# A change to a kernel

A Trainium2 kernel in raw Bass for eight cores. Each change is traced through the code before it is run; then its result is given, and at the end why.

## The reference

~~~python
import jax, jax.numpy as jnp
from jax import lax
import numpy as np
D_MODEL = 4096
BATCH = 4
SEQ = 2048
DEPTH = 1
MIX_WIDTH = D_MODEL
HEAD_DIM = 128
CONV_WIDTH = MIX_WIDTH // 2
GMLP_WIDTH = MIX_WIDTH - CONV_WIDTH
CONV_GROUPS = CONV_WIDTH // HEAD_DIM
GMLP_HEADS = GMLP_WIDTH // HEAD_DIM
CONV_K = 3
CHUNK = 128
D_FF = 4 * D_MODEL
IN_PROJ_WIDTH = 3 * CONV_WIDTH + 2 * GMLP_WIDTH
EPS = 1e-5
kernel_name = "hybrid_shortconv_gmlp_block"
def rmsnorm(x, g):
    xf = x.astype(jnp.float32)
    inv = lax.rsqrt(jnp.mean(xf * xf, axis=-1, keepdims=True) + EPS)
    return (xf * inv * g.astype(jnp.float32)).astype(x.dtype)
def short_conv_mixer(b_gate, c_gate, h_in, conv_w):
    h = c_gate * h_in
    S = h.shape[1]
    hp = jnp.pad(h, ((0, 0), (CONV_K - 1, 0), (0, 0)))
    y = conv_w[0] * hp[:, 0:S]
    for k in range(1, CONV_K):
        y = y + conv_w[k] * hp[:, k:k + S]
    return b_gate * y
def chunked_spatial_gating(u, v, spatial_w, spatial_b):
    bsz, S, _ = v.shape
    n_chunks = S // CHUNK
    causal = jnp.tril(jnp.ones((CHUNK, CHUNK), dtype=bool))
    w = jnp.where(causal[None], spatial_w, jnp.zeros((), spatial_w.dtype))
    vc = v.reshape(bsz, n_chunks, CHUNK, GMLP_HEADS, HEAD_DIM)
    s = jnp.einsum('hts,bcshd->bcthd', w, vc) + spatial_b.T[None, None, :, :, None]
    return u * s.reshape(bsz, S, GMLP_WIDTH)
def setup_inputs(seed: int = 0) -> dict:
    key = jax.random.key(seed)
    ks = jax.random.split(key, 13)
    f32 = jnp.float32
    x = jax.random.normal(ks[0], (BATCH, SEQ, D_MODEL), f32)
    mix_norm_g = 1.0 + 0.02 * jax.random.normal(ks[1], (DEPTH, D_MODEL), f32)
    w_in = jax.random.normal(ks[2], (DEPTH, D_MODEL, IN_PROJ_WIDTH), f32) * D_MODEL ** -0.5
    conv_w = jax.random.normal(ks[3], (DEPTH, CONV_K, CONV_WIDTH), f32) * CONV_K ** -0.5
    spatial_w = jax.random.normal(ks[4], (DEPTH, GMLP_HEADS, CHUNK, CHUNK), f32) * (0.5 * CHUNK ** -0.5)
    spatial_b = 1.0 + 0.02 * jax.random.normal(ks[5], (DEPTH, GMLP_HEADS, CHUNK), f32)
    conv_out_norm_g = 1.0 + 0.02 * jax.random.normal(ks[6], (DEPTH, CONV_WIDTH), f32)
    gmlp_out_norm_g = 1.0 + 0.02 * jax.random.normal(ks[7], (DEPTH, GMLP_WIDTH), f32)
    w_out = jax.random.normal(ks[8], (DEPTH, MIX_WIDTH, D_MODEL), f32) * MIX_WIDTH ** -0.5
    mlp_norm_g = 1.0 + 0.02 * jax.random.normal(ks[9], (DEPTH, D_MODEL), f32)
    w_up = jax.random.normal(ks[10], (DEPTH, D_MODEL, D_FF), f32) * D_MODEL ** -0.5
    w_down = jax.random.normal(ks[11], (DEPTH, D_FF, D_MODEL), f32) * D_FF ** -0.5
    final_norm_g = 1.0 + 0.02 * jax.random.normal(ks[12], (D_MODEL,), f32)
    return {"x": x, "mix_norm_g": mix_norm_g, "w_in": w_in, "conv_w": conv_w,
            "spatial_w": spatial_w, "spatial_b": spatial_b,
            "conv_out_norm_g": conv_out_norm_g, "gmlp_out_norm_g": gmlp_out_norm_g,
            "w_out": w_out, "mlp_norm_g": mlp_norm_g, "w_up": w_up, "w_down": w_down,
            "final_norm_g": final_norm_g}
def reference(x, mix_norm_g, w_in, conv_w, spatial_w, spatial_b, conv_out_norm_g,
              gmlp_out_norm_g, w_out, mlp_norm_g, w_up, w_down, final_norm_g):
    split_points = [CONV_WIDTH, 2 * CONV_WIDTH, 3 * CONV_WIDTH, 3 * CONV_WIDTH + GMLP_WIDTH]
    h = x
    for l in range(DEPTH):
        xn = rmsnorm(h, mix_norm_g[l])
        proj = jnp.einsum('bsd,de->bse', xn, w_in[l])
        b_gate, c_gate, h_in, u, v = jnp.split(proj, split_points, axis=-1)
        y_a = short_conv_mixer(b_gate, c_gate, h_in, conv_w[l])
        y_b = chunked_spatial_gating(jax.nn.gelu(u), jax.nn.gelu(v),
                                     spatial_w[l], spatial_b[l])
        y = jnp.concatenate([rmsnorm(y_a, conv_out_norm_g[l]),
                             rmsnorm(y_b, gmlp_out_norm_g[l])], axis=-1)
        h = h + jnp.einsum('bse,ed->bsd', y, w_out[l])
        xn = rmsnorm(h, mlp_norm_g[l])
        a = jnp.square(jax.nn.relu(jnp.einsum('bsd,df->bsf', xn, w_up[l])))
        h = h + jnp.einsum('bsf,fd->bsd', a, w_down[l])
    return rmsnorm(h, final_norm_g)
~~~

## The kernel

This version passes the check below. Parts that the changes do not touch are left out, as marked.

~~~python
import numpy as np
from contextlib import ExitStack
import concourse.bass as bass
import concourse.mybir as mybir
from concourse.bass_utils import run_bass_kernel_spmd
F32 = mybir.dt.float32
BF16 = mybir.dt.bfloat16
AF = mybir.ActivationFunctionType
ALU = mybir.AluOpType
AX = mybir.AxisListType
D = 4096
TOKC = 1024
H = 512
KC = 32
CW = 2048
DFF = 16384
EPS = 1e-5
NTT = 8
NW = 6
PB = 8192
class Tok:
    __slots__ = ("sem", "val")
    def __init__(self, sem, val):
        self.sem = sem
        self.val = val
class Buf:
    def __init__(self, name):
        self.name = name
        self.w = {}
        self.r = {}
        self.al = []
class Mem:
    def __init__(self):
        self.all = []
    def buf(self, name, lay, off, size):
        b = Buf(name)
        for lay2, o2, s2, b2 in self.all:
            if lay2 != lay and o2 < off + size and off < o2 + s2:
                b.al.append(b2)
                b2.al.append(b)
        self.all.append((lay, off, size, b))
        return b
class DmaSem:
    def __init__(self, sem):
        self.sem = sem
        self.val = 0
class Prog:
    def __init__(self, nc, es):
        self.nc = nc
        self.q = {e: [] for e in ("pe", "act", "dve", "pool", "sp")}
        self.sems = {}
        for e in ("pe", "act", "dve", "pool"):
            self.sems[e] = es.enter_context(nc.semaphore("c_" + e))
        self.cnt = {e: 0 for e in self.sems}
        self.waited = {}
    def wait(self, eng, tok):
        key = (eng, id(tok.sem))
        if self.waited.get(key, 0) >= tok.val:
            return
        self.waited[key] = tok.val
        sem, val = tok.sem, tok.val
        self.q[eng].append(lambda e: e.wait_ge(sem, val))
    def deps(self, eng, reads, writes, parts):
        need = {}
        def add(d):
            for k, t in d.items():
                if k not in need or need[k].val < t.val:
                    need[k] = t
# ... lines 69 to 77 left out
        for t in need.values():
            self.wait(eng, t)
    def commit(self, tok, reads, writes, parts):
        k = id(tok.sem)
        for b in reads:
            b.r[k] = tok
        for b in writes:
            b.w = {k: tok}
            b.r = {}
        for b in parts:
            b.w[k] = tok
    def op(self, eng, fn, reads=(), writes=(), parts=()):
        self.deps(eng, reads, writes, parts)
        self.cnt[eng] += 1
        sem = self.sems[eng]
        tok = Tok(sem, self.cnt[eng])
        self.q[eng].append(lambda e: fn(e).then_inc(sem, 1))
        self.commit(tok, reads, writes, parts)
        return tok
    def pe(self, fns, reads=(), writes=(), parts=()):
        self.deps("pe", reads, writes, parts)
        self.cnt["pe"] += 1
        sem = self.sems["pe"]
        tok = Tok(sem, self.cnt["pe"])
        for f in fns[:-1]:
            self.q["pe"].append(f)
        last = fns[-1]
        self.q["pe"].append(lambda e: last(e).then_inc(sem, 1))
        self.commit(tok, reads, writes, parts)
        return tok
    def dma(self, eng, dsem, fn, reads=(), writes=(), parts=()):
        self.deps(eng, reads, writes, parts)
        dsem.val += 16
        sem = dsem.sem
        tok = Tok(sem, dsem.val)
        self.q[eng].append(lambda e: fn(e).then_inc(sem, 16))
        self.commit(tok, reads, writes, parts)
        return tok
def build_nc():
    nc = bass.Bass("TRN2", target_bir_lowering=False)
    dt_in = lambda n, s: nc.dram_tensor(n, s, F32, kind="ExternalInput").ap()
# ... lines 119 to 128 left out
    sp_w = dt_in("sp_w", [16, 128, 128])
# ... lines 130 to 132 left out
    out = nc.dram_tensor("out", [TOKC, D], F32, kind="ExternalOutput").ap()
    h_d = nc.dram_tensor("h_d", [TOKC, D], F32, kind="Internal").ap()
    f_d = nc.dram_tensor("f_d", [TOKC, 2048], F32, kind="Internal").ap()
    a_d = nc.dram_tensor("a_d", [128, 128, TOKC], BF16, kind="Internal").ap()
    with ExitStack() as es:
        sb = lambda n, s, d: es.enter_context(nc.sbuf_tensor(n, s, d))
        X = sb("X", [128, KC * 514 + KC * 512], BF16)
        Y = sb("Y", [128, 16384], F32)
        WS = sb("WS", [128, NW * 4096], BF16)
        TMP = sb("TMP", [128, 6160], F32)
        WmT = sb("WmT", [128, 16 * 128], BF16)
        ident_f = sb("ident_f", [128, 128], F32)
        ident_b = sb("ident_b", [128, 128], BF16)
        ones_f = sb("ones_f", [128, 128], F32)
        biasr = sb("biasr", [128, 2 * 128], F32)
        convw = sb("convw", [128, 48], F32)
        gab = sb("gab", [128, 32], F32)
# ... lines 150 to 153 left out
        inv = sb("inv", [128, 48], F32)
        pst = [es.enter_context(nc.psum_tensor("ps%d" % i, [128, 512], F32)) for i in range(8)]
        P = Prog(nc, es)
        nsem = {"n": 0}
        def newsem():
            nsem["n"] += 1
            return DmaSem(es.enter_context(nc.semaphore("d%d" % nsem["n"])))
        XBO = KC * 514 * 2
        xv = [X[:, 0:KC * 514].rearrange("p (c t) -> p c t", t=514),
              X[:, KC * 514:].rearrange("p (c t) -> p c t", t=512)]
        MX, MY, MW, MT = Mem(), Mem(), Mem(), Mem()
        def xtok(half, kc, t0, n):
            o = (2 if half == 0 else 0) + t0
            return xv[half][:, kc, o:o + n]
        def yf(off, n):
            return Y[:, off // 4:off // 4 + n]
        def yb16(off, n):
            return Y[:, off // 4:off // 4 + n // 2].bitcast(BF16)
        def tf(off, n):
            return TMP[:, off // 4:off // 4 + n]
        def tb16(off, n):
            return TMP[:, off // 4:off // 4 + n // 2].bitcast(BF16)
        def wsf(off, n):
            return WS[:, off // 2:off // 2 + 2 * n].bitcast(F32)
        B_x1 = [MX.buf("x1_%d" % t, "x1", 0 if t < 4 else XBO, XBO if t < 4 else 32768) for t in range(NTT)]
        B_x1h = MX.buf("x1h", "x1", 0, XBO)
        B_x2 = [[MX.buf("x2_%d_%d" % (h, d), "x2", 0 if h == 0 else XBO, XBO if h == 0 else 32768)
                 for d in range(8)] for h in range(2)]
        B_acc = [[MX.buf("acc%d_%d" % (t, c), "acc", t * 8192 + c * 2048, 2048) for c in range(4)] for t in range(NTT)]
        acc = X[:, 0:32768].bitcast(F32).rearrange("p (t d) -> p t d", d=2048)
# ... lines 184 to 190 left out
        B_const = Buf("const")
        B_cw, B_gab, B_wm = Buf("cw"), Buf("gab"), Buf("wm")
        B_hs = [Buf("hs%d" % j) for j in range(16)]
        B_hd = [[Buf("hd%d_%d" % (t, c)) for c in range(8)] for t in range(NTT)]
        B_ad = [Buf("ad%d" % i) for i in range(8)]
        B_fd = [Buf("fd%d" % t) for t in range(NTT)]
        bk = {"n": 0}
        def bank():
            i = bk["n"] % 8
            bk["n"] += 1
            return pst[i], B_ps[i]
        conv_seq = [(j, 0) for j in range(4)] + [(j, 1) for j in range(4)] + [(j, None) for j in range(4, 16)]
        pieces = []
        for j, _ in conv_seq:
            pieces += [w_in[3 * j + k] for k in range(3)]
        for vb in range(4):
# ... lines 207 to 211 left out
        ws = {"issued": 0, "used": 0}
        def wissue(k=1):
            for _ in range(k):
                n = ws["issued"]
                if n >= len(pieces):
                    return
                ws["issued"] += 1
                s = n % NW
                src, dst = pieces[n], wslot[s]
                P.dma("pool", s_w[s], lambda e, src=src, dst=dst: e.dma_start(out=dst, in_=src), writes=[B_w[s]])
        def piece():
            n = ws["used"]
            assert n < ws["issued"]
            ws["used"] += 1
            return wslot[n % NW], B_w[n % NW]
        deferred = []
        def defer(n, fn):
            deferred.append([n, fn])
        def tick():
            ready = []
            for it in deferred:
                it[0] -= 1
            for it in list(deferred):
                if it[0] <= 0:
                    deferred.remove(it)
                    ready.append(it[1])
            for f in ready:
                f()
        def flush():
            while deferred:
                tick()
        grow = Y[0:2, 4096:8192]
        gbc = yf(16384, 4096)
        B_grow = MY.buf("grow", "grow", 16384, 16384)
        B_gbc = MY.buf("gbc", "pro", 16384, 16384)
        B_gbc.al.remove(B_grow)
        B_grow.al.remove(B_gbc)
        spw_f, spw_b = yf(0, 2048), yb16(8192, 2048)
        B_spw = MY.buf("spw", "pro", 0, 12288)
        par = yf(12288, 512)
        B_par = MY.buf("par", "pro", 12288, 2048)
        xst = [yf(32768, 4096), yf(49152, 4096),
               X[:, XBO // 2:XBO // 2 + 8192].bitcast(F32), X[:, XBO // 2 + 8192:XBO // 2 + 16384].bitcast(F32)]
        B_xst = [MY.buf("xs0", "pro", 32768, 16384), MY.buf("xs1", "pro", 49152, 16384),
                 MX.buf("xs2", "pro", XBO, 16384), MX.buf("xs3", "pro", XBO + 16384, 16384)]
        xslot = [0, 1, 2, 3, 0, 1, 0, 1]
        xn, junk = tb16(0, 4096), tb16(8192, 1024)
        B_xn, B_junk = MT.buf("xn", "pro", 0, 8192), MT.buf("junk", "pro", 8192, 2048)
        hst, hxn = wsf(4 * PB, 4096)[0:2, :], WS[0:2, 3 * 4096:4 * 4096]
        B_hst = MW.buf("hst", "pro", 4 * PB, 2 * PB)
        B_hxn = MW.buf("hxn", "pro", 3 * PB, PB)
        s_xs = [newsem() for _ in range(4)]
        s_one = [newsem() for _ in range(8)]
        P.dma("sp", s_one[0], lambda e: e.dma_start(out=hst, in_=xh), writes=[B_hst])
        P.dma("sp", s_one[1], lambda e: e.dma_start(out=grow, in_=mix_g.partition_broadcast(2)), writes=[B_grow])
        def xload(t):
            s = xslot[t]
            P.dma("sp", s_xs[s], lambda e, t=t, s=s: e.dma_start(out=xst[s], in_=x[t * 128:(t + 1) * 128, :]),
                  writes=[B_xst[s]])
        for t in range(4):
            xload(t)
        P.dma("act", s_one[2], lambda e: e.dma_start(out=par[0:48, 0:128],
                                                     in_=conv_w.rearrange("k (j p) -> (k j) p", p=128)), parts=[B_par])
        P.dma("act", s_one[3], lambda e: e.dma_start(out=par[0:16, 128:256],
                                                     in_=ga_d.rearrange("(j p) -> j p", p=128)), parts=[B_par])
        P.dma("act", s_one[4], lambda e: e.dma_start(out=par[0:16, 256:384],
                                                     in_=gb_d.rearrange("(j p) -> j p", p=128)), parts=[B_par])
        P.dma("act", s_one[5], lambda e: e.dma_start(out=spw_f.rearrange("p (h s) -> p h s", s=128),
                                                     in_=sp_w.rearrange("h t s -> t h s")), writes=[B_spw])
        P.op("dve", lambda e: e.memset(ones_f[:], 1.0), parts=[B_const])
        t_id = P.op("dve", lambda e: e.memset(ident_f[:], 0.0), parts=[B_const])
        P.op("pool", lambda e: e.affine_select(out=ident_f[:], in_=ident_f[:], pattern=[[-1, 128]],
                                               compare_op=ALU.not_equal, fill=1.0, base=0,
                                               channel_multiplier=1), writes=[B_const])
        P.op("dve", lambda e: e.tensor_copy(out=ident_b[:], in_=ident_f[:]), writes=[B_const])
        B_inv = Buf("inv")
        B_stx = [Buf("stx%d" % t) for t in range(9)]
        B_ix = [Buf("ix%d" % t) for t in range(9)]
        def x_stats(src, bsrc, t, n=128):
            for k in range(4):
                P.op("act", lambda e, k=k: e.activation(
                    out=junk[0:n, :], in_=src[0:n, k * 1024:(k + 1) * 1024], func=AF.Square,
                    accum_out=stx[0:n, t * 4 + k:t * 4 + k + 1]),
                    reads=[bsrc], writes=[B_junk], parts=[B_stx[t]])
            P.op("dve", lambda e: e.reduce_sum(out=inv[0:n, t:t + 1], in_=stx[0:n, t * 4:t * 4 + 4], axis=AX.X),
                 reads=[B_stx[t]], writes=[B_ix[t]])
            P.op("act", lambda e: e.activation(out=inv[0:n, t:t + 1], in_=inv[0:n, t:t + 1], func=AF.Sqrt,
                                               scale=1.0 / D, bias=EPS), reads=[B_ix[t]], writes=[B_ix[t]])
            P.op("dve", lambda e: e.reciprocal(out=inv[0:n, t:t + 1], in_=inv[0:n, t:t + 1]),
                 reads=[B_ix[t]], writes=[B_ix[t]])
        x_stats(hst, B_hst, 8, n=2)
        P.op("dve", lambda e: e.scalar_tensor_tensor(out=hxn, in0=hst, scalar=inv[0:2, 8:9], in1=grow,
                                                     op0=ALU.mult, op1=ALU.mult),
             reads=[B_hst, B_ix[8], B_grow], writes=[B_hxn])
        for k in range(8):
            b, bb = bank()
            P.pe([lambda e, b=b, k=k: e.matmul(b[:], lhsT=ones_f[0:1, :], rhs=grow[0:1, k * 512:(k + 1) * 512],
                                               start=True, stop=True)], reads=[B_grow, B_const], writes=[bb])
            P.op("act", lambda e, b=b, k=k: e.copy(out=gbc[:, k * 512:(k + 1) * 512], in_=b[:]),
                 reads=[bb], parts=[B_gbc, B_grow])
        b, bb = bank()
        fns = []
        hb16 = b[:].bitcast(BF16)
        for c in range(KC):
            fns.append(lambda e, c=c, hb16=hb16: e.transpose(out=hb16[:, c * 2:(c + 1) * 2],
                                                             in_=hxn[:, c * 128:(c + 1) * 128],
                                                             identity=ident_b[0:2, 0:2]))
        P.pe(fns, reads=[B_hxn, B_const], writes=[bb])
        P.op("dve", lambda e, hb16=hb16: e.tensor_copy(out=xv[0][:, :, 0:2],
                                                       in_=hb16[:, 0:64].rearrange("p (c t) -> p c t", t=2)),
             reads=[bb], writes=[B_x1h])
        b, bb = bank()
        P.pe([lambda e, b=b: e.transpose(out=b[:, 0:48], in_=par[0:48, 0:128], identity=ident_f[0:48, 0:48]),
              lambda e, b=b: e.transpose(out=b[:, 48:64], in_=par[0:16, 128:256], identity=ident_f[0:16, 0:16]),
              lambda e, b=b: e.transpose(out=b[:, 64:80], in_=par[0:16, 256:384], identity=ident_f[0:16, 0:16])],
             reads=[B_par, B_const], writes=[bb])
        P.op("dve", lambda e, b=b: e.tensor_copy(out=convw[:], in_=b[:, 0:48]), reads=[bb], writes=[B_cw])
        P.op("dve", lambda e, b=b: e.tensor_copy(out=gab[:], in_=b[:, 48:80]), reads=[bb], writes=[B_gab])
        def x_norm(t):
            src, bsrc = xst[xslot[t]], B_xst[xslot[t]]
            x_stats(src, bsrc, t)
            P.op("dve", lambda e: e.scalar_tensor_tensor(out=xn, in0=src, scalar=inv[:, t:t + 1], in1=gbc,
                                                         op0=ALU.mult, op1=ALU.mult),
                 reads=[bsrc, B_ix[t], B_gbc], writes=[B_xn])
        def x_turn(t):
            half, t0 = t // 4, (t % 4) * 128
            for f in range(4):
                b, bb = bank()
                b16 = b[:].bitcast(BF16)
                fns = []
                for i in range(8):
                    c = f * 8 + i
                    fns.append(lambda e, i=i, c=c, b16=b16: e.transpose(
                        out=b16[:, i * 128:(i + 1) * 128], in_=xn[:, c * 128:(c + 1) * 128], identity=ident_b[:]))
                P.pe(fns, reads=[B_xn, B_const], writes=[bb])
                o = (2 if half == 0 else 0) + t0
                dst = xv[half][:, f * 8:(f + 1) * 8, o:o + 128]
                srcp = b16.rearrange("p (c t) -> p c t", t=128)
                if f % 2 == 1:
                    P.op("act", lambda e, dst=dst, srcp=srcp: e.copy(out=dst, in_=srcp), reads=[bb], parts=[B_x1[t]])
                else:
                    P.op("dve", lambda e, dst=dst, srcp=srcp: e.tensor_copy(out=dst, in_=srcp),
                         reads=[bb], parts=[B_x1[t]])
        P.wait("pool", Tok(s_xs[2].sem, 16))
        for t in range(4):
            x_norm(t)
            x_turn(t)
            if t == 0:
                wissue(NW)
            if t < 2:
                xload(4 + t)
        def spatial_weights():
            P.op("pool", lambda e: e.affine_select(out=spw_f.rearrange("p (h s) -> p h s", s=128),
                                                   in_=spw_f.rearrange("p (h s) -> p h s", s=128),
                                                   pattern=[[0, 16], [-1, 128]], compare_op=ALU.is_ge,
                                                   fill=0.0, base=0, channel_multiplier=1), writes=[B_spw])
            P.op("dve", lambda e: e.tensor_copy(out=spw_b, in_=spw_f), reads=[B_spw], writes=[B_spw])
            for hf_ in range(2):
                b, bb = bank()
                b16 = b[:].bitcast(BF16)
                fns = []
                for i in range(8):
                    h = hf_ * 8 + i
                    fns.append(lambda e, i=i, h=h, b16=b16: e.transpose(
                        out=b16[:, i * 128:(i + 1) * 128], in_=spw_b[:, h * 128:(h + 1) * 128], identity=ident_b[:]))
                P.pe(fns, reads=[B_spw, B_const], writes=[bb])
                P.op("dve", lambda e, hf_=hf_, b16=b16: e.tensor_copy(
                    out=WmT[:, hf_ * 1024:(hf_ + 1) * 1024], in_=b16), reads=[bb], parts=[B_wm])
        spatial_weights()
        CO = 10240
        hfv = [tf(CO + i * 2056, 514) for i in range(2)]
        B_hf = [MT.buf("hf%d" % i, "conv", CO + i * 2056, 2056) for i in range(2)]
        t1 = [tf(CO + 4112 + i * 2048, 512) for i in range(2)]
        B_t1 = [MT.buf("t1_%d" % i, "conv", CO + 4112 + i * 2048, 2048) for i in range(2)]
        sq = tf(CO + 8208, 512)
        B_sq = MT.buf("sq", "conv", CO + 8208, 2048)
        SA = CO + 10256
        ssa = [tf(SA + i * 2048, 512) for i in range(2)]
# ... lines 390 to 392 left out
        def proj_group(wv, bw, half):
            b, bb = bank()
            fns = []
            for kc in range(KC):
                fns.append(lambda e, kc=kc, b=b: e.matmul(
                    b[:], lhsT=wv[:, kc * 128:(kc + 1) * 128], rhs=xtok(half, kc, 0, H),
                    start=(kc == 0), stop=(kc == KC - 1)))
            P.pe(fns, reads=[bw] + B_x1[half * 4:half * 4 + 4], writes=[bb])
            return b, bb
        def halo_group(wv, bw):
            b, bb = bank()
            fns = []
            for kc in range(KC):
                fns.append(lambda e, kc=kc, b=b: e.matmul(
                    b[:, 0:2], lhsT=wv[:, kc * 128:(kc + 1) * 128], rhs=xv[0][:, kc, 0:2],
                    start=(kc == 0), stop=(kc == KC - 1)))
            P.pe(fns, reads=[bw, B_x1h], writes=[bb])
            return b, bb
        def conv_c(j, half, wv, bw):
            b, bb = proj_group(wv, bw, half)
            P.op("act", lambda e: e.copy(out=hfv[half][:, 2:514], in_=b[:]), reads=[bb], writes=[B_hf[half]])
            if half == 0:
                b2, bb2 = halo_group(wv, bw)
                P.op("act", lambda e: e.copy(out=hfv[0][:, 0:2], in_=b2[:, 0:2]), reads=[bb2], parts=[B_hf[0]])
# ... lines 417 to 438 left out
        def conv_b(j, half, wv, bw):
            b, bb = proj_group(wv, bw, half)
            tv, bt = t1[half], B_t1[half]
            P.op("dve", lambda e: e.tensor_tensor(out=tv, in0=b[:], in1=tv, op=ALU.mult), reads=[bb], writes=[bt])
            P.op("act", lambda e: e.activation(out=yT[:, j, half * H:(half + 1) * H], in_=tv, func=AF.Copy,
                                               scale=gab[:, j:j + 1]), reads=[bt, B_gab], writes=[B_y[j][half]])
            P.op("act", lambda e: e.activation(out=sq, in_=tv, func=AF.Square), reads=[bt], writes=[B_sq])
            P.op("dve", lambda e: e.tensor_tensor(out=ssa[half], in0=ssa[half], in1=sq, op=ALU.add),
                 reads=[B_sq], writes=[B_ssa[half]])
        pro = [lambda: x_norm(4), lambda: x_turn(4), lambda: (xload(6), x_norm(5)), lambda: x_turn(5),
               lambda: (xload(7), x_norm(6)), lambda: x_turn(6), lambda: x_norm(7), lambda: x_turn(7)]
        for j, hsel in conv_seq:
            for fn in (conv_c, conv_h, conv_b):
                wv, bw = piece()
                for half in ((0, 1) if hsel is None else (hsel,)):
                    fn(j, half, wv, bw)
                    if pro:
                        pro.pop(0)()
                    tick()
                wissue()
        gv = tb16(0, 4096).rearrange("p (c n) -> p c n", n=512)
        B_gv = MT.buf("gv", "gm", 0, 8192)
        tbv = [tf(8192 + i * 2048, 512) for i in range(2)]
        B_tb = [MT.buf("tb%d" % i, "gm", 8192 + i * 2048, 2048) for i in range(2)]
        gu = [tf(12288 + i * 2048, 512) for i in range(2)]
        B_gu = [MT.buf("gu%d" % i, "gm", 12288 + i * 2048, 2048) for i in range(2)]
# ... lines 465 to 469 left out
        def bias_load(hd):
            s = hd % 2
            P.dma("sp", s_bias[s], lambda e: e.dma_start(out=biasr[:, s * 128:(s + 1) * 128],
                                                         in_=sp_b[hd].partition_broadcast(128)), writes=[B_bias[s]])
# ... lines 474 to 477 left out
        B_ia, B_ib = Buf("ia"), Buf("ib")
        def inv_tok(ss, bss, col, bout):
            b, bb = bank()
            fns = []
# ... lines 482 to 548 left out
        NU = 8
# ... lines 550 to 557 left out
        B_sth = [Buf("sth%d" % t) for t in range(NTT)]
        def un_load(dc, t):
            P.dma("sp", s_un[t], lambda e: e.dma_start(out=un[t], in_=x[t * 128:(t + 1) * 128,
                                                                      dc * 512:(dc + 1) * 512]), writes=[B_un[t]])
        def g2_load(dc):
            P.dma("sp", s_g2[dc % 2], lambda e: e.dma_start(
                out=g2[dc % 2], in_=mlp_g[dc * 512:(dc + 1) * 512].partition_broadcast(128)), writes=[B_g2[dc % 2]])
        def turn2(dc, t, xi):
            b, bb = bank()
            b16 = b[:].bitcast(BF16)
            fns = []
            for i in range(4):
                fns.append(lambda e, i=i: e.transpose(out=b16[:, i * 128:(i + 1) * 128],
                                                      in_=xb[xi][:, i * 128:(i + 1) * 128], identity=ident_b[:]))
            P.pe(fns, reads=[B_xb[xi], B_const], writes=[bb])
            half = t // 4
            o = (2 if half == 0 else 0) + (t % 4) * 128
            P.op("dve", lambda e: e.tensor_copy(out=xv[half][:, dc * 4:dc * 4 + 4, o:o + 128],
                                                in_=b16[:, 0:512].rearrange("p (c t) -> p c t", t=128)),
                 reads=[bb], parts=[B_x2[half][dc]])
# ... lines 578 to 580 left out
        for dc in range(8):
            for half in range(2):
                wp = [piece() for _ in range(2)]
                for t in range(NTT):
# ... lines 585 to 598 left out
                    if half == 1:
# ... lines 600 to 603 left out
                        bj, bbj = bank()
                        P.op("act", lambda e, t=t, dc=dc, bj=bj: e.activation(
                            out=bj[:], in_=un[t], func=AF.Square, accum_out=sth[:, t * 8 + dc:t * 8 + dc + 1]),
                            reads=[B_un[t]], writes=[bbj], parts=[B_sth[t]])
                        P.dma("sp", s_un[t], lambda e, t=t, dc=dc: e.dma_start(
                            out=h_d[t * 128:(t + 1) * 128, dc * 512:(dc + 1) * 512], in_=un[t]),
                            reads=[B_un[t]], writes=[B_hd[t][dc]])
                        if dc + 1 < 8:
                            un_load(dc + 1, t)
                        defer(1, lambda dc=dc, t=t, xi=xi: turn2(dc, t, xi))
                wissue(2)
                if half == 0 and dc + 1 < 8:
                    g2_load(dc + 1)
        flush()
        B_i2 = Buf("i2")
        P.op("dve", lambda e: e.tensor_reduce(out=inv[:, 32:40], in_=sth[:].rearrange("p (t c) -> p t c", c=8),
                                              axis=AX.X, op=ALU.add), reads=B_sth, writes=[B_i2])
        P.op("dve", lambda e: e.tensor_scalar(out=inv[:, 32:40], in0=inv[:, 32:40], scalar1=1.0 / D, scalar2=EPS,
                                              op0=ALU.mult, op1=ALU.add), reads=[B_i2], writes=[B_i2])
        P.op("dve", lambda e: e.reciprocal(out=inv[:, 32:40], in_=inv[:, 32:40]), reads=[B_i2], writes=[B_i2])
        NA = 6
# ... lines 625 to 631 left out
        def ab_load(kb):
            s = abn["n"] % 2
            abn["n"] += 1
            P.dma("sp", s_ab[s], lambda e: e.dma_start(
                out=ab[s], in_=a_d[kb * 16:(kb + 1) * 16].rearrange("c p t -> p c t")),
                reads=[B_ad[kb]], writes=[B_ab[s]])
        for f in range(128):
# ... lines 639 to 656 left out
            if f == 100:
                ab_load(0)
                ab_load(1)
        gf = tf(0, 4096)
        B_gf = MT.buf("gf", "down", 0, 16384)
        P.dma("act", s_one[6], lambda e: e.dma_start(out=gf, in_=fin_g.partition_broadcast(128)), writes=[B_gf])
        s_acc = [newsem() for _ in range(4)]
        s_fd = [newsem() for _ in range(NTT)]
        s_o = [newsem() for _ in range(NTT)]
        B_stf = [Buf("stf%d" % t) for t in range(NTT)]
        B_if = [Buf("if%d" % t) for t in range(NTT)]
        h_v = h_d.rearrange("(t p) d -> p t d", p=128)
        def acc_load(ch, c):
            col = ch * 2048 + c * 512
            P.dma("sp", s_acc[c], lambda e: e.dma_start(out=acc[:, :, c * 512:(c + 1) * 512],
                                                        in_=h_v[:, :, col:col + 512]),
                  reads=[B_hd[t][ch * 4 + c] for t in range(NTT)], writes=[B_acc[t][c] for t in range(NTT)])
        FS = [tf(16384, 2048)]
        B_fs = [MT.buf("fs0", "down", 16384, 8192)]
# ... lines 676 to 680 left out
        s_fs = [newsem() for _ in range(5)]
        def fs_load(t):
            s = t % 5
            P.dma("sp", s_fs[s], lambda e: e.dma_start(out=FS[s], in_=f_d[t * 128:(t + 1) * 128, :]),
                  reads=[B_fd[t]], writes=[B_fs[s]])
        def down_group(wp, blk, bblk, t, c, ch, last):
            b, bb = bank()
            fns = []
            for cc in range(16):
                wv = wp[cc // 8][0]
                fns.append(lambda e, cc=cc, b=b, wv=wv: e.matmul(
                    b[:], lhsT=blk[:, cc, t * 128:(t + 1) * 128], rhs=wv[:, (cc % 8) * 512:(cc % 8 + 1) * 512],
                    start=(cc == 0), stop=(cc == 15)))
            P.pe(fns, reads=[q[1] for q in wp] + [bblk], writes=[bb])
            dst = acc[:, t, c * 512:(c + 1) * 512]
            P.op("dve", lambda e: e.scalar_tensor_tensor(out=dst, in0=b[:], scalar=inv[:, 32 + t:33 + t], in1=dst,
                                                         op0=ALU.mult, op1=ALU.add),
                 reads=[bb, B_i2], writes=[B_acc[t][c]])
            if last:
                bj, bbj = bank()
                k = t * 8 + ch * 4 + c
                P.op("act", lambda e: e.activation(out=bj[:], in_=dst, func=AF.Square, accum_out=stf[:, k:k + 1]),
                     reads=[B_acc[t][c]], writes=[bbj], parts=[B_stf[t]])
        def finish(t):
            col = 40 + t
            P.op("dve", lambda e: e.reduce_sum(out=inv[:, col:col + 1], in_=stf[:, t * 8:t * 8 + 8], axis=AX.X),
                 reads=[B_stf[t]], writes=[B_if[t]])
            P.op("act", lambda e: e.activation(out=inv[:, col:col + 1], in_=inv[:, col:col + 1], func=AF.Sqrt,
                                               scale=1.0 / D, bias=EPS), reads=[B_if[t]], writes=[B_if[t]])
            P.op("dve", lambda e: e.reciprocal(out=inv[:, col:col + 1], in_=inv[:, col:col + 1]),
                 reads=[B_if[t]], writes=[B_if[t]])
            s = t % 5
            av = acc[:, t, :]
            P.op("dve", lambda e: e.scalar_tensor_tensor(out=FS[s], in0=FS[s], scalar=inv[:, col:col + 1],
                                                         in1=gf[:, 0:2048], op0=ALU.mult, op1=ALU.mult),
                 reads=[B_if[t], B_gf], writes=[B_fs[s]])
            P.dma("sp", s_fs[s], lambda e: e.dma_start(out=out[t * 128:(t + 1) * 128, 0:2048], in_=FS[s]),
                  reads=[B_fs[s]])
            P.op("dve", lambda e: e.scalar_tensor_tensor(out=av, in0=av, scalar=inv[:, col:col + 1],
                                                         in1=gf[:, 2048:4096], op0=ALU.mult, op1=ALU.mult),
                 reads=[B_if[t], B_gf], writes=B_acc[t])
            P.dma("sp", s_o[t], lambda e: e.dma_start(out=out[t * 128:(t + 1) * 128, 2048:4096], in_=av),
                  reads=B_acc[t])
            if t + 5 < NTT:
                fs_load(t + 5)
        for c in range(4):
            acc_load(0, c)
        for ch in range(2):
            for kb in range(8):
                n = ch * 8 + kb
                blk, bblk = ab[n % 2], B_ab[n % 2]
                last = kb == 7
# ... lines 733 to 746 left out
                if n + 2 < 16:
                    ab_load((n + 2) % 8)
                if last and ch == 1:
                    wp = [[piece() for _ in range(2)] for _ in range(2)]
                    for t in range(NTT):
                        for c in range(2):
                            down_group(wp[c], blk, bblk, t, 2 + c, ch, True)
                        finish(t)
        for d in s_fs + s_o:
            P.wait("sp", Tok(d.sem, d.val))
        with nc.Block() as block:
            @block.sync
            def _(e):
                for f in P.q["sp"]:
                    f(e)
            @block.gpsimd
            def _(e):
                for f in P.q["pool"]:
                    f(e)
            @block.tensor
            def _(e):
                for f in P.q["pe"]:
                    f(e)
            @block.scalar
            def _(e):
                for f in P.q["act"]:
                    f(e)
            @block.vector
            def _(e):
                for f in P.q["dve"]:
                    f(e)
# ... lines 778 to 823 left out
~~~

## The check

Each version is built for the chip and then run in the instruction-level simulator with its race detector on. The run must end, and the outputs must be finite and agree with the reference within bounds. A version can fail by a data race, a semaphore race, a deadlock, NaN or inf, wrong values, a read of memory that it has not written, or a refusal by the build. The simulator fills memory that was never written with NaN and refuses most reads of bytes that still belong to an earlier tile.

## Change 1, to the kernel above

~~~diff
--- before.py
+++ after.py
@@ -16,6 +16,7 @@
 DFF = 16384
 EPS = 1e-5
 NTT = 8
+NS = 8
 NW = 6
 PB = 8192
 class Tok:
@@ -199,7 +200,7 @@
             i = bk["n"] % 8
             bk["n"] += 1
             return pst[i], B_ps[i]
-        conv_seq = [(j, 0) for j in range(4)] + [(j, 1) for j in range(4)] + [(j, None) for j in range(4, 16)]
+        conv_seq = [(j, 0) for j in range(NS)] + [(j, 1) for j in range(NS)] + [(j, None) for j in range(NS, 16)]
         pieces = []
         for j, _ in conv_seq:
             pieces += [w_in[3 * j + k] for k in range(3)]
@@ -242,12 +243,11 @@
                 tick()
         grow = Y[0:2, 4096:8192]
         gbc = yf(16384, 4096)
-        B_grow = MY.buf("grow", "grow", 16384, 16384)
-        B_gbc = MY.buf("gbc", "pro", 16384, 16384)
-        B_gbc.al.remove(B_grow)
-        B_grow.al.remove(B_gbc)
+        B_grow = Buf("grow")
+        B_gbc = [MY.buf("gbc%d" % k, "pro", 16384 + k * 2048, 2048) for k in range(8)]
         spw_f, spw_b = yf(0, 2048), yb16(8192, 2048)
-        B_spw = MY.buf("spw", "pro", 0, 12288)
+        B_spw = MY.buf("spw", "pro", 0, 8192)
+        B_spb = MY.buf("spb", "pro", 8192, 4096)
         par = yf(12288, 512)
         B_par = MY.buf("par", "pro", 12288, 2048)
         xst = [yf(32768, 4096), yf(49152, 4096),
@@ -255,8 +255,10 @@
         B_xst = [MY.buf("xs0", "pro", 32768, 16384), MY.buf("xs1", "pro", 49152, 16384),
                  MX.buf("xs2", "pro", XBO, 16384), MX.buf("xs3", "pro", XBO + 16384, 16384)]
         xslot = [0, 1, 2, 3, 0, 1, 0, 1]
-        xn, junk = tb16(0, 4096), tb16(8192, 1024)
-        B_xn, B_junk = MT.buf("xn", "pro", 0, 8192), MT.buf("junk", "pro", 8192, 2048)
+        junk = tb16(8192, 1024)
+        xn = [tb16(0, 4096), yb16(0, 4096)]
+        B_xn = [MT.buf("xn0", "pro", 0, 8192), MY.buf("xn1", "pro2", 0, 8192)]
+        B_junk = MT.buf("junk", "pro", 8192, 2048)
         hst, hxn = wsf(4 * PB, 4096)[0:2, :], WS[0:2, 3 * 4096:4 * 4096]
         B_hst = MW.buf("hst", "pro", 4 * PB, 2 * PB)
         B_hxn = MW.buf("hxn", "pro", 3 * PB, PB)
@@ -270,14 +272,14 @@
                   writes=[B_xst[s]])
         for t in range(4):
             xload(t)
+        P.dma("act", s_one[5], lambda e: e.dma_start(out=spw_f.rearrange("p (h s) -> p h s", s=128),
+                                                     in_=sp_w.rearrange("h t s -> t h s")), writes=[B_spw])
         P.dma("act", s_one[2], lambda e: e.dma_start(out=par[0:48, 0:128],
                                                      in_=conv_w.rearrange("k (j p) -> (k j) p", p=128)), parts=[B_par])
         P.dma("act", s_one[3], lambda e: e.dma_start(out=par[0:16, 128:256],
                                                      in_=ga_d.rearrange("(j p) -> j p", p=128)), parts=[B_par])
         P.dma("act", s_one[4], lambda e: e.dma_start(out=par[0:16, 256:384],
                                                      in_=gb_d.rearrange("(j p) -> j p", p=128)), parts=[B_par])
-        P.dma("act", s_one[5], lambda e: e.dma_start(out=spw_f.rearrange("p (h s) -> p h s", s=128),
-                                                     in_=sp_w.rearrange("h t s -> t h s")), writes=[B_spw])
         P.op("dve", lambda e: e.memset(ones_f[:], 1.0), parts=[B_const])
         t_id = P.op("dve", lambda e: e.memset(ident_f[:], 0.0), parts=[B_const])
         P.op("pool", lambda e: e.affine_select(out=ident_f[:], in_=ident_f[:], pattern=[[-1, 128]],
@@ -299,51 +301,64 @@
                                                scale=1.0 / D, bias=EPS), reads=[B_ix[t]], writes=[B_ix[t]])
             P.op("dve", lambda e: e.reciprocal(out=inv[0:n, t:t + 1], in_=inv[0:n, t:t + 1]),
                  reads=[B_ix[t]], writes=[B_ix[t]])
-        x_stats(hst, B_hst, 8, n=2)
-        P.op("dve", lambda e: e.scalar_tensor_tensor(out=hxn, in0=hst, scalar=inv[0:2, 8:9], in1=grow,
-                                                     op0=ALU.mult, op1=ALU.mult),
-             reads=[B_hst, B_ix[8], B_grow], writes=[B_hxn])
-        for k in range(8):
+        def halo_norm():
+            x_stats(hst, B_hst, 8, n=2)
+            P.op("dve", lambda e: e.scalar_tensor_tensor(out=hxn, in0=hst, scalar=inv[0:2, 8:9], in1=grow,
+                                                         op0=ALU.mult, op1=ALU.mult),
+                 reads=[B_hst, B_ix[8], B_grow], writes=[B_hxn])
+        def halo_turn():
             b, bb = bank()
-            P.pe([lambda e, b=b, k=k: e.matmul(b[:], lhsT=ones_f[0:1, :], rhs=grow[0:1, k * 512:(k + 1) * 512],
-                                               start=True, stop=True)], reads=[B_grow, B_const], writes=[bb])
-            P.op("act", lambda e, b=b, k=k: e.copy(out=gbc[:, k * 512:(k + 1) * 512], in_=b[:]),
-                 reads=[bb], parts=[B_gbc, B_grow])
-        b, bb = bank()
-        fns = []
-        hb16 = b[:].bitcast(BF16)
-        for c in range(KC):
-            fns.append(lambda e, c=c, hb16=hb16: e.transpose(out=hb16[:, c * 2:(c + 1) * 2],
-                                                             in_=hxn[:, c * 128:(c + 1) * 128],
-                                                             identity=ident_b[0:2, 0:2]))
-        P.pe(fns, reads=[B_hxn, B_const], writes=[bb])
-        P.op("dve", lambda e, hb16=hb16: e.tensor_copy(out=xv[0][:, :, 0:2],
-                                                       in_=hb16[:, 0:64].rearrange("p (c t) -> p c t", t=2)),
-             reads=[bb], writes=[B_x1h])
-        b, bb = bank()
-        P.pe([lambda e, b=b: e.transpose(out=b[:, 0:48], in_=par[0:48, 0:128], identity=ident_f[0:48, 0:48]),
-              lambda e, b=b: e.transpose(out=b[:, 48:64], in_=par[0:16, 128:256], identity=ident_f[0:16, 0:16]),
-              lambda e, b=b: e.transpose(out=b[:, 64:80], in_=par[0:16, 256:384], identity=ident_f[0:16, 0:16])],
-             reads=[B_par, B_const], writes=[bb])
-        P.op("dve", lambda e, b=b: e.tensor_copy(out=convw[:], in_=b[:, 0:48]), reads=[bb], writes=[B_cw])
-        P.op("dve", lambda e, b=b: e.tensor_copy(out=gab[:], in_=b[:, 48:80]), reads=[bb], writes=[B_gab])
+            fns = []
+            hb16 = b[:].bitcast(BF16)
+            for c in range(KC):
+                fns.append(lambda e, c=c: e.transpose(out=hb16[:, c * 2:(c + 1) * 2],
+                                                      in_=hxn[:, c * 128:(c + 1) * 128],
+                                                      identity=ident_b[0:2, 0:2]))
+            P.pe(fns, reads=[B_hxn, B_const], writes=[bb])
+            P.op("dve", lambda e: e.tensor_copy(out=xv[0][:, :, 0:2],
+                                                in_=hb16[:, 0:64].rearrange("p (c t) -> p c t", t=2)),
+                 reads=[bb], writes=[B_x1h])
+        def gain_rows():
+            for k in range(8):
+                b, bb = bank()
+                P.pe([lambda e, b=b, k=k: e.matmul(b[:], lhsT=ones_f[0:1, :], rhs=grow[0:1, k * 512:(k + 1) * 512],
+                                                   start=True, stop=True)], reads=[B_grow, B_const], writes=[bb])
+                if k % 2 == 0:
+                    P.op("act", lambda e, b=b, k=k: e.copy(out=gbc[:, k * 512:(k + 1) * 512], in_=b[:]),
+                         reads=[bb], writes=[B_gbc[k]])
+                else:
+                    P.op("dve", lambda e, b=b, k=k: e.tensor_copy(out=gbc[:, k * 512:(k + 1) * 512], in_=b[:]),
+                         reads=[bb], writes=[B_gbc[k]])
+        def params():
+            b, bb = bank()
+            P.pe([lambda e: e.transpose(out=b[:, 0:48], in_=par[0:48, 0:128], identity=ident_f[0:48, 0:48]),
+                  lambda e: e.transpose(out=b[:, 48:64], in_=par[0:16, 128:256], identity=ident_f[0:16, 0:16]),
+                  lambda e: e.transpose(out=b[:, 64:80], in_=par[0:16, 256:384], identity=ident_f[0:16, 0:16])],
+                 reads=[B_par, B_const], writes=[bb])
+            P.op("dve", lambda e: e.tensor_copy(out=convw[:], in_=b[:, 0:48]), reads=[bb], writes=[B_cw])
+            P.op("dve", lambda e: e.tensor_copy(out=gab[:], in_=b[:, 48:80]), reads=[bb], writes=[B_gab])
         def x_norm(t):
             src, bsrc = xst[xslot[t]], B_xst[xslot[t]]
-            x_stats(src, bsrc, t)
-            P.op("dve", lambda e: e.scalar_tensor_tensor(out=xn, in0=src, scalar=inv[:, t:t + 1], in1=gbc,
+            xo, bxo = (xn[t % 2], B_xn[t % 2]) if t < 4 else (xn[0], B_xn[0])
+            P.op("dve", lambda e: e.scalar_tensor_tensor(out=xo, in0=src, scalar=inv[:, t:t + 1], in1=gbc,
                                                          op0=ALU.mult, op1=ALU.mult),
-                 reads=[bsrc, B_ix[t], B_gbc], writes=[B_xn])
+                 reads=[bsrc, B_ix[t]] + B_gbc, writes=[bxo])
         def x_turn(t):
             half, t0 = t // 4, (t % 4) * 128
+            xo, bxo = (xn[t % 2], B_xn[t % 2]) if t < 4 else (xn[0], B_xn[0])
+            banks = [bank() for _ in range(4)]
             for f in range(4):
-                b, bb = bank()
+                b, bb = banks[f]
                 b16 = b[:].bitcast(BF16)
                 fns = []
                 for i in range(8):
                     c = f * 8 + i
                     fns.append(lambda e, i=i, c=c, b16=b16: e.transpose(
-                        out=b16[:, i * 128:(i + 1) * 128], in_=xn[:, c * 128:(c + 1) * 128], identity=ident_b[:]))
-                P.pe(fns, reads=[B_xn, B_const], writes=[bb])
+                        out=b16[:, i * 128:(i + 1) * 128], in_=xo[:, c * 128:(c + 1) * 128], identity=ident_b[:]))
+                P.pe(fns, reads=[bxo, B_const], writes=[bb])
+            for f in range(4):
+                b, bb = banks[f]
+                b16 = b[:].bitcast(BF16)
                 o = (2 if half == 0 else 0) + t0
                 dst = xv[half][:, f * 8:(f + 1) * 8, o:o + 128]
                 srcp = b16.rearrange("p (c t) -> p c t", t=128)
@@ -352,20 +367,13 @@
                 else:
                     P.op("dve", lambda e, dst=dst, srcp=srcp: e.tensor_copy(out=dst, in_=srcp),
                          reads=[bb], parts=[B_x1[t]])
-        P.wait("pool", Tok(s_xs[2].sem, 16))
-        for t in range(4):
-            x_norm(t)
-            x_turn(t)
-            if t == 0:
-                wissue(NW)
-            if t < 2:
-                xload(4 + t)
         def spatial_weights():
             P.op("pool", lambda e: e.affine_select(out=spw_f.rearrange("p (h s) -> p h s", s=128),
                                                    in_=spw_f.rearrange("p (h s) -> p h s", s=128),
                                                    pattern=[[0, 16], [-1, 128]], compare_op=ALU.is_ge,
                                                    fill=0.0, base=0, channel_multiplier=1), writes=[B_spw])
-            P.op("dve", lambda e: e.tensor_copy(out=spw_b, in_=spw_f), reads=[B_spw], writes=[B_spw])
+            P.op("dve", lambda e: e.tensor_copy(out=spw_b, in_=spw_f), reads=[B_spw], writes=[B_spb])
+        def spatial_turn():
             for hf_ in range(2):
                 b, bb = bank()
                 b16 = b[:].bitcast(BF16)
@@ -374,10 +382,32 @@
                     h = hf_ * 8 + i
                     fns.append(lambda e, i=i, h=h, b16=b16: e.transpose(
                         out=b16[:, i * 128:(i + 1) * 128], in_=spw_b[:, h * 128:(h + 1) * 128], identity=ident_b[:]))
-                P.pe(fns, reads=[B_spw, B_const], writes=[bb])
+                P.pe(fns, reads=[B_spb, B_const], writes=[bb])
                 P.op("dve", lambda e, hf_=hf_, b16=b16: e.tensor_copy(
                     out=WmT[:, hf_ * 1024:(hf_ + 1) * 1024], in_=b16), reads=[bb], parts=[B_wm])
+        def stats(t):
+            x_stats(xst[xslot[t]], B_xst[xslot[t]], t)
+        gain_rows()
+        stats(0)
         spatial_weights()
+        P.wait("pool", Tok(s_xs[2].sem, 16))
+        wissue(4)
+        x_norm(0)
+        stats(1)
+        x_turn(0)
+        x_norm(1)
+        stats(2)
+        x_turn(1)
+        params()
+        x_norm(2)
+        stats(3)
+        x_turn(2)
+        x_norm(3)
+        halo_norm()
+        x_turn(3)
+        halo_turn()
+        wissue(2)
+        spatial_turn()
         CO = 10240
         hfv = [tf(CO + i * 2056, 514) for i in range(2)]
         B_hf = [MT.buf("hf%d" % i, "conv", CO + i * 2056, 2056) for i in range(2)]
@@ -445,15 +475,22 @@
             P.op("act", lambda e: e.activation(out=sq, in_=tv, func=AF.Square), reads=[bt], writes=[B_sq])
             P.op("dve", lambda e: e.tensor_tensor(out=ssa[half], in0=ssa[half], in1=sq, op=ALU.add),
                  reads=[B_sq], writes=[B_ssa[half]])
-        pro = [lambda: x_norm(4), lambda: x_turn(4), lambda: (xload(6), x_norm(5)), lambda: x_turn(5),
-               lambda: (xload(7), x_norm(6)), lambda: x_turn(6), lambda: x_norm(7), lambda: x_turn(7)]
+        def gated_load(t):
+            P.wait("sp", Tok(P.sems["pe"], P.cnt["pe"]))
+            xload(t)
+        pro = {0: lambda: xload(4), 3: lambda: gated_load(5), 5: lambda: stats(4), 6: lambda: x_norm(4),
+               7: lambda: x_turn(4), 8: lambda: (gated_load(6), stats(5)), 9: lambda: x_norm(5),
+               10: lambda: x_turn(5), 12: lambda: gated_load(7), 14: lambda: stats(6), 15: lambda: x_norm(6),
+               16: lambda: x_turn(6), 18: lambda: stats(7), 19: lambda: x_norm(7), 20: lambda: x_turn(7)}
+        gi = 0
         for j, hsel in conv_seq:
             for fn in (conv_c, conv_h, conv_b):
                 wv, bw = piece()
                 for half in ((0, 1) if hsel is None else (hsel,)):
                     fn(j, half, wv, bw)
-                    if pro:
-                        pro.pop(0)()
+                    if gi in pro:
+                        pro[gi]()
+                    gi += 1
                     tick()
                 wissue()
         gv = tb16(0, 4096).rearrange("p (c n) -> p c n", n=512)
@@ -609,8 +646,11 @@
                             out=h_d[t * 128:(t + 1) * 128, dc * 512:(dc + 1) * 512], in_=un[t]),
                             reads=[B_un[t]], writes=[B_hd[t][dc]])
                         if dc + 1 < 8:
-                            un_load(dc + 1, t)
+                            for t2 in ([t - 2] if 2 <= t < 7 else [5, 6] if t == 7 else []):
+                                un_load(dc + 1, t2)
                         defer(1, lambda dc=dc, t=t, xi=xi: turn2(dc, t, xi))
+                    if half == 0 and dc > 0 and t == 0:
+                        un_load(dc, 7)
                 wissue(2)
                 if half == 0 and dc + 1 < 8:
                     g2_load(dc + 1)
@@ -663,6 +703,7 @@
         s_acc = [newsem() for _ in range(4)]
         s_fd = [newsem() for _ in range(NTT)]
         s_o = [newsem() for _ in range(NTT)]
+        s_p = [newsem() for _ in range(NTT)]
         B_stf = [Buf("stf%d" % t) for t in range(NTT)]
         B_if = [Buf("if%d" % t) for t in range(NTT)]
         h_v = h_d.rearrange("(t p) d -> p t d", p=128)
@@ -701,6 +742,10 @@
                 k = t * 8 + ch * 4 + c
                 P.op("act", lambda e: e.activation(out=bj[:], in_=dst, func=AF.Square, accum_out=stf[:, k:k + 1]),
                      reads=[B_acc[t][c]], writes=[bbj], parts=[B_stf[t]])
+                if ch == 0 or c < 2:
+                    g0 = ch * 2048 + c * 512
+                    P.op("dve", lambda e: e.tensor_tensor(out=dst, in0=dst, in1=gf[:, g0:g0 + 512], op=ALU.mult),
+                         reads=[B_gf], writes=[B_acc[t][c]])
         def finish(t):
             col = 40 + t
             P.op("dve", lambda e: e.reduce_sum(out=inv[:, col:col + 1], in_=stf[:, t * 8:t * 8 + 8], axis=AX.X),
@@ -710,17 +755,21 @@
             P.op("dve", lambda e: e.reciprocal(out=inv[:, col:col + 1], in_=inv[:, col:col + 1]),
                  reads=[B_if[t]], writes=[B_if[t]])
             s = t % 5
-            av = acc[:, t, :]
-            P.op("dve", lambda e: e.scalar_tensor_tensor(out=FS[s], in0=FS[s], scalar=inv[:, col:col + 1],
-                                                         in1=gf[:, 0:2048], op0=ALU.mult, op1=ALU.mult),
-                 reads=[B_if[t], B_gf], writes=[B_fs[s]])
+            P.op("act", lambda e: e.activation(out=FS[s], in_=FS[s], func=AF.Copy, scale=inv[:, col:col + 1]),
+                 reads=[B_if[t]], writes=[B_fs[s]])
             P.dma("sp", s_fs[s], lambda e: e.dma_start(out=out[t * 128:(t + 1) * 128, 0:2048], in_=FS[s]),
                   reads=[B_fs[s]])
+            av = acc[:, t, 1024:2048]
             P.op("dve", lambda e: e.scalar_tensor_tensor(out=av, in0=av, scalar=inv[:, col:col + 1],
-                                                         in1=gf[:, 2048:4096], op0=ALU.mult, op1=ALU.mult),
-                 reads=[B_if[t], B_gf], writes=B_acc[t])
-            P.dma("sp", s_o[t], lambda e: e.dma_start(out=out[t * 128:(t + 1) * 128, 2048:4096], in_=av),
-                  reads=B_acc[t])
+                                                         in1=gf[:, 3072:4096], op0=ALU.mult, op1=ALU.mult),
+                 reads=[B_if[t], B_gf], writes=B_acc[t][2:4])
+            P.dma("act", s_o[t], lambda e: e.dma_start(out=out[t * 128:(t + 1) * 128, 3072:4096], in_=av),
+                  reads=B_acc[t][2:4])
+            au = acc[:, t, 0:1024]
+            P.op("act", lambda e: e.activation(out=au, in_=au, func=AF.Copy, scale=inv[:, col:col + 1]),
+                 reads=[B_if[t]], writes=B_acc[t][0:2])
+            P.dma("sp", s_p[t], lambda e: e.dma_start(out=out[t * 128:(t + 1) * 128, 2048:3072], in_=au),
+                  reads=B_acc[t][0:2])
             if t + 5 < NTT:
                 fs_load(t + 5)
         for c in range(4):
@@ -752,7 +801,7 @@
                         for c in range(2):
                             down_group(wp[c], blk, bblk, t, 2 + c, ch, True)
                         finish(t)
-        for d in s_fs + s_o:
+        for d in s_fs + s_o + s_p:
             P.wait("sp", Tok(d.sem, d.val))
         with nc.Block() as block:
             @block.sync
~~~

### Trace

1. The hunks, in order.
- `NS = 8`; `conv_seq` runs half 0 for j 0..7, then half 1 for j 0..7, then both halves for j 8..15.
- `B_grow` becomes a plain `Buf`; `B_gbc` becomes eight 2048-byte pieces of Y at 16384.
- `B_spw` is split into `B_spw` (0..8192) and `B_spb` (8192..12288).
- `xn` gets a second slot in Y at 0..8192.
- The `sp_w` load moves ahead of the `par` loads on the act queue.
- The prologue is cut into functions and reordered: `gain_rows`, `stats(0)`, `spatial_weights`, the pool wait, `wissue(4)`, the x tiles, `halo_norm`, `halo_turn`, `wissue(2)`, `spatial_turn`.
- `x_turn` takes four banks before its copies.
- `pro` becomes a dict keyed by group number, with `gated_load`.
- `un_load` is delayed by about two tiles.
- The final gain moves into `down_group`; `finish` is split over act and dve, with new semaphores `s_p`.

2. `conv_seq` and `pro`. Groups 0..23 are half 0 (8 j × 3). The last `pro` entry is 20, `x_turn(7)`. The first half-1 group is 24, so `B_x1[4..7]` have all their writers recorded before `proj_group` reads them. Slot 0 of `xst`: `x_norm(0)`, load 4 at group 0, `x_norm(4)` at 6, load 6 at 8. Slot 1: load 5 at 3, `x_norm(5)` at 9, load 7 at 12, `x_norm(7)` at 19. Each load follows the last reader. `gated_load` waits for a PE count already recorded, and those PE groups need x tiles loaded earlier on the same queue, so no cycle shows.

3. Does a conv output overwrite prologue data too early? `conv_b` writes `yT[:, j, half * H...]`. The declaration of `yT` is left out; at 1024 bf16 tokens per j, a row is 2048 bytes, so j 0..7 would reach byte 16384 and stop at `gbc`. The gain row is last needed by `x_norm(7)` at group 19, and j = 8 starts only after both half passes. `xn[1]` (Y 0..8192) is used only for t = 1 and 3, since t ≥ 4 takes `xn[0]`. This holds.

4. `grow` against `gbc`. Both occupy Y 16384..32768, and `halo_norm` now reads `grow` after `gain_rows` has overwritten rows 0 and 1. Copy k waits for the matmul that read slice k, and writes 1.0 times the gain there, which is what both rows held. `halo_norm` on dve follows `x_norm(0)`, whose `reads=[bsrc, B_ix[t]] + B_gbc` names all eight pieces, so the act copies have been awaited. The data agree. The `Buf("grow")` no longer aliases later Y layouts, but the pass over j ≥ 8 is far behind: `B_hxn` feeds `halo_turn` on PE, and its copy `B_x1h` feeds the first `halo_group`, so later writes come through that chain.

5. `xn[1]` against `spw_f`. They share Y 0..8192 under the layouts "pro2" and "pro", so `Mem.buf` links them. `spatial_weights` copies `spw_f` into `spw_b` before `x_norm(1)` is recorded, and `spatial_turn` reads only `spw_b` at 8192..12288. The body of `deps` is partly left out; the links exist. Nothing is lost here.

6. Weight slots against the halo rows. The placements are `hst, hxn = wsf(4 * PB, 4096)[0:2, :], WS[0:2, 3 * 4096:4 * 4096]`. With PB = 8192 bytes, `hst` lies on slots 4 and 5 (32768..49152) and `hxn` on 24576..32768, that is slot 3. The slot rule is `s = n % NW`. The line that builds `wslot` is left out, but WS is `NW * 4096` bf16 wide, six slots of PB bytes.

Before the change `wissue(NW)` came in the t = 0 trip, after the halo transposes had been recorded. Now `wissue(4)` is recorded before `halo_norm()`. Its trips are n = 0, 1, 2, 3, so s = 0, 1, 2, 3. The fourth DMA writes slot 3 with `pieces[3]`.

7. Is `hxn` finished by then? No. It has not been written yet. `halo_norm` comes after `x_norm(3)` and does `scalar_tensor_tensor(out=hxn, ...)` with `writes=[B_hxn]`. `B_hxn` is in MW at 3 * PB, layout "pro"; the passing order needed the link between it and the weight slot for its WAR wait. With that link dve waits for the slot-3 DMA, then writes the halo rows over partitions 0 and 1 of all 4096 columns. So the two writes are ordered, and no race follows, but the weight rows are gone. `halo_turn` reads the right `hxn`; the halo itself is correct.

8. Is slot 3 reloaded before use? `wissue(2)` issues n = 4 and 5, into slots 4 and 5, after `hst` is read. The next issue into slot 3 is n = 9, after piece 3 has been consumed. `pieces[3]` is the second entry of `conv_seq`, (1, 0), k = 0: `w_in[3 * 1 + 0]`, used by `conv_c(1, 0, ...)` at group 3. `piece()` returns `wslot[3]` and `proj_group` reads all 128 partitions of it. No line restores the rows.

9. Size of the damage. In each of 32 `kc` chunks, two of 128 contraction rows hold normalized x values (near 1) in place of weights (near 1/64). That puts 64 products of order one into each output of the group, a spread near 8 against a correct spread near 1, for 128 channels and 512 tokens, wherever the halo rows are real tokens. Where a core begins a sequence the halo would be zeros, and 64 of 4096 terms vanish. On the other cores the conv branch's sum of squares grows several times, so `ssa` and the norm of the whole conv half are disturbed too. Everything stays finite.

10. Remaining places. `un_load`: t2 = 0..4 at t = 2..6, then 5 and 6 at t = 7, and 7 in the next dc at half 0, t = 0; all eight are covered, each after its store to `h_d`, with the same `s_un` ordered through `B_un`. `finish`: chunks with ch = 0 or c < 2 get the gain in `down_group` after the Square read of `dst`, so `FS` and `au` need only the scale; columns 3072..4096 still take `gf[:, 3072:4096]`. The store into `f_d` is in left-out lines. `s_p` is awaited at the end. Activations with a `[128,1]` scale and a DMA from act are legal; the Trainium skill's ScalarE page lists scale as a per-partition pointer operand.

11. `x_turn` banks: four consecutive banks of eight, each transposed by PE and then copied with `reads=[bb]`. The copies start after all four PE groups are recorded, and reuse waits on `B_ps`. Nothing opens.

12. Weighing. The fault of steps 6 to 9 occurs on every schedule: slot 3 is filled, then overwritten by `hxn`, then multiplied as a weight tile. The recorded order makes it a finite corruption and not a race, assuming the slot buffers carry the alias links. The forecast is that the run ends and the output comparison fails.

Verdict before the run: it gives wrong values (chance of passing: 4 in 100).

### Result

The version gave wrong values.

~~~text
output 0 (4, 2048, 4096): relative error 2.717e-01 (under 2e-2 is asked for); farthest at (0, 1037, 3556): -1.4187016487121582 for 1.8942939043045044
~~~

## Trying a fix

Steps 6 to 9 found this fault. Token 1037 of batch 0 in the message lies in a range that follows real halo tokens, and 2.717e-01 fits a finite corruption. A repair must issue `pieces[3]` after `halo_turn()`; moving that one issue keeps the new prologue order.

~~~diff
--- before.py
+++ after.py
@@ -392,5 +392,5 @@
         spatial_weights()
         P.wait("pool", Tok(s_xs[2].sem, 16))
-        wissue(4)
+        wissue(3)
         x_norm(0)
         stats(1)
@@ -407,5 +407,5 @@
         x_turn(3)
         halo_turn()
-        wissue(2)
+        wissue(3)
         spatial_turn()
         CO = 10240
~~~

The early call now fills slots 0 to 2, which hold no halo data. The later call fills 3, 4 and 5 once every read of `hxn` and `hst` is recorded, so the alias links, likely the ones that ordered the passing version, hold those DMAs back. Six pieces are still issued before the first group. Pool waits only on halo work that needs nothing later from Pool, so no cycle arises. The remaining risk is a second value fault in the left-out lines, such as the `f_d` store. Chance of passing: 92 in 100.

The patched version passed the check.

The pass bears out the placement fault and the rest of the change as this check tests it; the patched version was not run on a chip. The patch cures the fault: slot 3 is now loaded after its last halo read. It is one repair and not the only one, as the "must" above would have it: recording `halo_norm()` and `halo_turn()` before the early issue, or keeping `hxn` outside the slots filled early, would also keep the weight tile whole. It gives up the early issue of `pieces[3]`, which must wait for the halo transposes. The alias links that hold that DMA back, and the split of the tokens over the cores, were guessed from left-out lines.

## Why change 1 failed

The rule that decides the case comes from `deps` and `commit`: the tracker orders accesses as they are recorded and does not know which data must survive. Likely `Mem` links `B_hxn` to the slot buffer, which would explain why no race was reported; the link kept an order that was wrong. Before the change, `wissue(NW)` was recorded after the halo transposes, and that protected the weight tile. A chip would run the same overwrite and be harmed; it was not run there.

The trace in hindsight. Steps 6 to 8 decided the case, and they hold: the slots filled early, the halo rows written afterwards, no reload before group 3.

Step 6 rested on the left-out `wslot` line, step 7 on the left-out slot buffers and part of `deps`, step 3 on the left-out `yT`, and step 9 on a zero halo at a sequence start. The failing result fits the readings of steps 6 and 7, and the pass after moving just the fourth piece supports them. The patched version keeps the rest of the change, so the doubts of steps 4, 5, 10 and 11 are settled for the simulator. The size estimate of step 9 was not tested by itself.

To carry over. When weight prefetches are moved ahead of a prologue step that borrows a weight slot as scratch, list the slots that the early issues fill and check that the borrowed slot's last scratch read is recorded before its load. Dependency tracking by recorded order will order the overwrite without preventing it.
